# A change to a kernel

A Trainium2 kernel in raw Bass. Each change is traced through the code before it is run; then its result is given, and at the end why.

## The inputs

From the reference program:

~~~python
D_MODEL = 2048
BATCH = 1
SEQ = 256
DEPTH = 1
CTX_LEN = 256
GRID_W = 64
N_DIR = 2
D_MIX = D_MODEL
SSD_WIDTH = D_MIX // 2
GDN_WIDTH = D_MIX - SSD_WIDTH
SSD_HEAD_DIM = 64
SSD_HEADS = SSD_WIDTH // SSD_HEAD_DIM
SSD_GROUPS = 2
SSD_HEADS_PER_GROUP = SSD_HEADS // SSD_GROUPS
SSD_STATE = 128
SSD_CONV_DIM = SSD_WIDTH + 2 * SSD_GROUPS * SSD_STATE
GDN_HEAD_DIM = 128
GDN_HEADS = GDN_WIDTH // GDN_HEAD_DIM
GDN_CONV_DIM = 3 * GDN_WIDTH
CONV_K = 5
CHUNK = 128
EPS = 1e-6
OFF_XBC = D_MIX
OFF_DT = OFF_XBC + SSD_CONV_DIM
OFF_QKV = OFF_DT + N_DIR * SSD_HEADS
OFF_BETA = OFF_QKV + GDN_CONV_DIM
OFF_ALPHA = OFF_BETA + N_DIR * GDN_HEADS
IN_DIM = OFF_ALPHA + N_DIR * GDN_HEADS
DEPTH_2 = 2
ATTN_WIDTH = D_MODEL // 2
CONV_WIDTH = D_MODEL - ATTN_WIDTH
N_HEADS = 8
HEAD_DV = ATTN_WIDTH // N_HEADS
HEAD_DK = HEAD_DV // 2
N_CONV_GROUPS = 8
CONV_K_2 = 3
D_FF = 4 * D_MODEL
NUM_BUCKETS = 32
MAX_DISTANCE = 128
MAX_EXACT = NUM_BUCKETS // 2
Q_BLOCK = 128
NEG = -1e30
def setup_inputs(seed=0):
    out = dict(first_inputs(seed))
    for name, value in second_inputs(seed + 1).items():
        if name != "x":
            out[name + "_2"] = value
    return out
def setup_inputs(seed=0):
    import zlib
    import numpy as np
    out = dict(_drawn_inputs(seed))
    spreads = {}
    factors = {'conv_ssd_b': 4.064,
     'ssd_d': 2.739,
     'gdn_norm_w': 3.864,
     'q_norm_g_2': 7.083,
     'k_norm_g_2': 5.802,
     'lambda_q1_2': 2.673,
     'subln_g_2': 4.763}
    for name, (base, spread) in spreads.items():
        noise = np.random.default_rng([zlib.crc32(name.encode()), seed]).standard_normal(out[name].shape)
        drawn = base * np.exp(spread * noise) if base else spread * noise
        out[name] = jnp.asarray(drawn.astype(out[name].dtype))
    for name, factor in factors.items():
        out[name] = (out[name] * factor).astype(out[name].dtype)
    return out
~~~

## The kernel

This version passes the check below. Parts that the changes do not touch are left out, as marked.

~~~python
import math
import numpy as np
import concourse.bass as bass
from concourse import mybir
from contextlib import ExitStack
F32 = mybir.dt.float32
F32R = mybir.dt.float32r
ACT = mybir.ActivationFunctionType
ALU = mybir.AluOpType
AX = mybir.AxisListType
ds = bass.ds
P = 128
D = 2048
KT = D // P
L = 256
# ... lines 16 to 18 left out
HG = 8
# ... lines 20 to 31 left out
LOG_EXP = "natural_log_exp_and_others"
# ... lines 33 to 145 left out
    def ahead(self, k):
        return Unit(self.c + k, self.i, self.groups)
class Chain:
# ... lines 149 to 151 left out
        self.before, self.per = self.base + self.n, per
# ... lines 153 to 160 left out
    def wait(self, at=None):
        self.eng.wait_ge(self.sem, self.base + self.n if at is None else at)
    def link(self, instruction):
        self.add(instruction)
        self.wait()
def build(nc, stream, x_dram, const_dram, bucket_dram, par_dram, rel_dram, out_dram, scratch):
    ctx = ExitStack()
    with ctx:
# ... lines 169 to 225 left out
        g_M = [put(f"g_M{j}", 8 * P) for j in range(2)]
# ... lines 227 to 230 left out
        g_ke, g_vb, g_r = g_M[0], g_M[1], g_X[:, 4 * P:6 * P]
# ... lines 232 to 279 left out
        psum = [ctx.enter_context(nc.psum_tensor(f"bank{k}", [P, 512], F32)) for k in range(8)]
# ... lines 281 to 292 left out
        names = """ld_par ld_masks ld_rel cols_set c_silu c_ready sq0 sq0_used x_sq x_sq_used ss1 rs1_ready coef_set shift_set
# ... lines 294 to 297 left out
            vn_mm vn_ready s_mm s_ready o_mm osq_ready oss o_rs head_done bc_ready b_turned
# ... lines 299 to 304 left out
        S = {n: sem(n) for n in names}
        def split_act(act, u):
            act.wait_ge(raw_ready[u.raw], (u.turn + 1) * 16)
            if u.frees is not None:
                act.wait_ge(unit_done, u.frees)
            act.copy(w_hi[u.slot][:], raw[u.raw][:]).then_inc(hi_ready, 1)
# ... lines 311 to 348 left out
        def tiles(eng, g, per, body, own=None):
# ... lines 350 to 416 left out
        def _(pool):
# ... lines 418 to 451 left out
            own.link(pool.memset(n_acc[:], 0.0))
# ... lines 453 to 457 left out
            for e in range(2, 1 + 2 * LAYERS):
# ... lines 459 to 465 left out
                with pool.Fori(0, KT - 1) as i:
                    own.begin(i, 2)
                    own.link(squared(i))
                    own.link(pool.tensor_tensor(n_acc[:], n_acc[:], n_sq[:], ALU.add))
# ... lines 470 to 483 left out
        def _(pe):
# ... lines 485 to 550 left out
            def head(i):
                def ahead(j, k0, k1):
                    unit_mm(pe, Unit(U_GDN + 4 + j, i), u_hi3, u_lo3, T if j in (1, 2) else L, part=(k0, k1))
# ... lines 554 to 590 left out
                        for g in (0, 2, 1, 3):
                            r, b = slice(g * B32, (g + 1) * B32), (g % 2) * 4 + c
                            last = mm(psum[6][r, x], g_T32[r, b * B32:(b + 1) * B32], g_X32[r, x], start=True, stop=True)
                        for g in (0, 3):
                            r, o, b = slice(g * B32, (g + 1) * B32), slice((g ^ 1) * B32, (g ^ 1) * B32 + B32), (g % 2) * 4 + c
                            last = mm(psum[5][o, x], g_X32[r, x], g_T32[r, b * B32:(b + 1) * B32],
                                      start=True, stop=True)
                    return last
                def halves64():
                    for c in range(C):
                        for d in range(2):
                            r, o, at = slice(d * 64, d * 64 + 64), slice(64 - d * 64, P - d * 64), (d * 4 + c) * P
                            last = mm(psum[4][r, L + c * 64:L + (c + 1) * 64], g_L[o, at + d * 64:at + d * 64 + 64],
                                      g_U[o, at + 64 - d * 64:at + P - d * 64], start=True, stop=True)
                    return last
                def halves64_new():
                    for c in range(C):
                        for d in range(2):
                            r, at = slice(d * 64, d * 64 + 64), (d * 4 + c) * P + d * 64
                            last = mm(psum[6 + d][r, L + c * 64:L + (c + 1) * 64], g_T[r, at:at + 64], g_X32[r, c * 64:(c + 1) * 64],
                                      start=True, stop=True)
                    return last
                for level in range(1, LEVELS):
                    m = within32(level) if level < PACKED else quarters32() if level == PACKED else halves64()
                    m.then_inc(S["x32_mm"], 1)
                    j, k0, k1 = FILL_X[level]
                    ahead(j, k0, k1 - 1)
                    if level == 2:
                        pe.wait_ge(S["aq_ready"], i + 1)
                        turn(2, kn).then_inc(S["nw_mm"], 1)
                        turn(3, [g_v[:, c * P:(c + 1) * P] for c in range(C)]).then_inc(S["nw_mm"], 1)
                    pe.wait_ge(S["x32_ready"], i * 6 + level)
                    if level == 6:
                        pe.wait_ge(S["ut_ready"], i * 8 + 6)
                    ahead(j, k1 - 1, k1)
                    m = within32_new(level) if level < PACKED else quarters32_new() if level == PACKED else halves64_new()
                    m.then_inc(S["uu_mm"], 1)
                    for j, k0, k1 in FILL_U[level][:-1]:
                        ahead(j, k0, k1)
                    j, k0, k1 = FILL_U[level][-1]
                    ahead(j, k0, k1 - 1)
                    if level < 6:
                        pe.wait_ge(S["ut_ready"], i * 8 + level)
                    if level == 6:
                        pe.wait_ge(S["tok_used"], i + 2)
                    ahead(j, k1 - 1, k1)
                for step in range(4):
                    for d in range(2):
                        c = ORDER[d][step]
                        b = d * 4 + c
                        if step:
                            pe.wait_ge(S["s_ready"], i * 6 + (2 * (step - 1) + d + 2))
                            mm(psum[2 + d][:, P:2 * P], kn[c], g_S[:, d * P:(d + 1) * P], start=True, stop=True
                               ).then_inc(S["ks_mm"], 1)
                        if step >= 2:
                            a = d * 2 + c
                            mm(psum[4][:, c * P:(c + 1) * P], g_S[:, d * P:(d + 1) * P], g_qd[:, a * P:(a + 1) * P],
                               start=(step == 2 and d == 0), stop=False, skip_group_check=True)
                    if step:
                        ahead(3, *FILL_STEP[step][0])
                    for d in range(2):
                        c = ORDER[d][step]
                        b = d * 4 + c
                        if step:
                            pe.wait_ge(S["r_ready"], i * 6 + (2 * (step - 1) + d + 2))
                            r = g_r[:, d * P:(d + 1) * P]
                        else:
                            pe.wait_ge(S["ut_ready"], i * 8 + (6 + d + 1))
                            r = g_vb[:, b * P:(b + 1) * P]
                        mm(psum[6 + d][:, 0:P], g_U[:, b * P:(b + 1) * P], r, start=True, stop=True).then_inc(S["vn_mm"], 1)
                    ahead(3, *FILL_STEP[step][1])
                    for d in range(2):
                        c = ORDER[d][step]
                        b = d * 4 + c
                        pe.wait_ge(S["vn_ready"], i * 8 + (2 * step + d + 1))
                        v = g_vn[:, d * P:(d + 1) * P]
                        if step < 3:
                            mm(psum[2 + d][:, 0:P], g_ke[:, b * P:(b + 1) * P], v, start=True, stop=True).then_inc(S["s_mm"], 1)
                        if step >= 2:
                            a = d * 2 + c
# ... lines 671 to 679 stand in the diff
            leave(pe, 1)
            unit_mm(pe, Unit(U_SSD + 1), u_hi3, u_lo3, T, part=(0, 9))
            pe.wait_ge(S["bc_ready"], 4)
            for g in range(2):
                m = turn(2 + g, [s_bt[:, g * T + c * P:g * T + (c + 1) * P] for c in range(C)])
            for g in range(2):
                m = each(4, [(s_bt[:, g * T + c * P:g * T + (c + 1) * P], s_ct[:, g * L + c * P:g * L + (c + 1) * P])
                             for c in range(2)], at=g * 2 * P)
            m.then_inc(S["b_turned"], 1)
            unit_mm(pe, Unit(U_SSD + 1), u_hi3, u_lo3, T, part=(9, 12))
            def group_sums(g):
                pe.wait_ge(S["grp_sq"], g + 1)
                for k in range(4):
                    m = mm(psum[5][:, 0:L], ONES, s_sq[:, k * L:(k + 1) * L], start=(k == 0), stop=(k == 3))
                m.then_inc(S["grp_ss"], 1)
            for t in range(TS):
                g = t // 4
                x, z = Unit(U_SSD + 2 * t + 1), Unit(U_SSD + min(2 * t + 2, 15))
                pe.wait_ge(S["sw_ready"], t + 1)
                pe.wait_ge(S["bc_tok"], 1)
                for d in range(2):
                    m = each(3 + d, [(s_w[:, d * 8 + e:d * 8 + e + 1].broadcast_to([P, P]), K("tri", d))
                                     for e in range(4)])
                m.then_inc(S["s_rows"], 1)
                pe.wait_ge(S["sx_ready"], t + 1)
                turn(2, [s_x[t % 2][:, c * P:(c + 1) * P] for c in range(C)]).then_inc(S["s_tok"], 1)
                if t + 1 < TS:
                    unit_mm(pe, x, u_hi3, u_lo3, T, part=(0 if t else 12, KT))
                z_begun = 6 if t in (0, TS - 1) else 0
                if z_begun:
                    unit_mm(pe, z, u_hi3, u_lo3, L, part=(0, z_begun))
                if t == 5:
                    pe.wait_ge(S["grp_rs"], 1)
                pe.wait_ge(S["s_de_ready"], t + 1)
                for d in range(2):
                    m = each(5 + d, [(s_btok[:, g * T + c * P:g * T + (c + 1) * P],
                                      s_de[:, (d * 4 + c) * P:(d * 4 + c + 1) * P]) for c in ORDER[d][0:3]])
                m.then_inc(S["st_mm"], 1)
                unit_mm(pe, z, u_hi3, u_lo3, L, part=(z_begun, KT))
                pe.wait_ge(S["s_mc_ready"], t + 1)
                pe.wait_ge(S["h_ready"], t + 2)
                for e in range(2):
                    for c in range(2):
                        o = psum[7][e * 64:e * 64 + 64, c * P:(c + 1) * P]
                        for d in range(2):
                            b = (d * 2 + c) * 2 + e
                            x = s_dt[:, (d * 2 + c) * P + e * 64:(d * 2 + c) * P + e * 64 + 64]
                            mm(o, x, s_M[:, b * P:(b + 1) * P], start=(c == 0 and d == 0), stop=False, skip_group_check=True)
                            at = (d * 3 + ORDER[d].index(c) - 1) * P + e * 64
                            m = mm(o, s_H[:, at:at + 64], s_C[:, b * P:(b + 1) * P], start=False, stop=(d == 1),
                                   skip_group_check=True)
                m.then_inc(S["y_mm"], 1)
                if t == 4:
                    group_sums(0)
            mixed_order = [*range(8, KT), *range(8)]
            quarters = (S["y_ready"], {8: 1, 12: 2, 0: 3, 4: 4})
            unit_mm(pe, Unit(U_WOUT), y_hi3, y_lo3, L, quarters, mixed_order, part=(0, 8))
            group_sums(1)
            unit_mm(pe, Unit(U_WOUT), y_hi3, y_lo3, L, quarters, mixed_order, part=(8, 12))
            unit_mm(pe, Unit(U_WOUT + 1), y_hi3, y_lo3, L, None, mixed_order, part=(0, 8))
            unit_mm(pe, Unit(U_WOUT), y_hi3, y_lo3, L, quarters, mixed_order, part=(12, KT))
            unit_mm(pe, Unit(U_WOUT + 1), y_hi3, y_lo3, L, None, mixed_order, part=(8, KT))
            for j in range(2, 4):
                unit_mm(pe, Unit(U_WOUT + j), y_hi3, y_lo3, L)
            pe.wait_ge(S["turned_ready"], 16)
            def flip(k):
                if k >= 5:
                    pe.wait_ge(S["flip_read"], k - 4)
                mm(psum[2 + k % 5][:], K("flip"), turned[:, k * 512:(k + 1) * 512], start=True, stop=True).then_inc(S["flip_mm"], 1)
            def gate_columns(i):
                pe.wait_ge(S["gate_used"], i * 4 + 4)
                for j in range(4):
                    at = i * 4 + j
                    m = mm(psum[7][:, at:at + 1], gate_acc[:, at * P:(at + 1) * P], ONES[:, 0:1], start=True, stop=True, skip_group_check=True)
                m.then_inc(S["gate_mm"], 1)
            for i in range(KT // 4 - 1):
                for j in range(4):
                    unit_mm(pe, Unit(U_WOUT + 4 + j, i), y_hi3, y_lo3, L)
                    if i < 2 and j % 2:
                        flip(4 * i + j - 1)
# ... lines 760 to 842 left out
                        hi, lo = (a[:, (q % 2) * KT * L:(q % 2 + 1) * KT * L].rearrange("p (k t) -> p k t", t=L)
                                  for a in (a_hi, a_lo))
                    opening = (kind, q) == ("up", 0)
                    if opening:
                        first_normed(Unit(c), 2 + 2 * l)
                        for j in range(1, 4):
                            unit_mm(pe, Unit(c + j), hi, lo, L)
                    with pe.Fori(int(opening), KT // 4) as i:
                        for j in range(4):
                            unit_mm(pe, Unit(c + j, i), hi, lo, L)
                    c += KT
        @block.scalar
        def _(act):
            own = Chain(act, S["act_own"])
            f = act.activation
            def root(out, in_, tmp, scale, last, bias=None):
                own.link(f(tmp, in_, ACT.Ln, bias=EPS_C, scale=scale))
                f(out, tmp, ACT.Exp, bias=ZERO_C if bias is None else bias, scale=-0.5).then_inc(S[last], 1)
            act.dma_start(keep[:], const_dram[:, 0:KEEP]).then_inc(S["ld_par"], 16)
            act.dma_start(pars[:, 0:N_PAR], par_dram).then_inc(S["ld_par"], 16)
            def quarter(a, g, d):
                return d3(a[g * B32:(g + 1) * B32, d * 512:d * 512 + 512], P)[:, :, (g ^ 1) * B32:(g ^ 1) * B32 + B32]
            def padded(u, j, split=True):
                v = u.ahead(j)
                act.wait_ge(unit_done, v.n + 1)
                bank = psum[v.bank]
                m = act.copy(rows4(g_pad[j][:, 2:PADW]), d3(bank[:, 0:L], ROW))
                if j:
                    m = act.copy(g_pad[j][:, PADW:PADW + L], bank[:, L:T])
                m.then_inc(S["pad_ready"], 1)
                if split:
                    split_act(act, v.ahead(2))
            def silu(i, k, j):
                out = (g_q, g_k, g_v)[j]
                act.wait_ge(S["conv_done"], i * 3 + (k * 3 + j + 1))
                m = f(d3(out[:, 0:L], ROW), rows4(g_acc[j][:, 0:264]), ACT.Silu)
                if j:
                    m = f(out[:, L:T], g_acc[j][:, 264:520], ACT.Silu)
                return m
            def squared():
                f(g_X[:, 0:T], g_k[:], ACT.Square)
                f(g_X[:, T:T + L], g_q[:], ACT.Square).then_inc(S["sq_ready"], 1)
            def head(i, more):
                u = Unit(U_GDN, i)
                z = u.ahead(3)
                gate = x_res[:, ds(i * L + HG * L, L)]
                act.wait_ge(unit_done, z.n + 1)
                act.copy(gate, psum[z.bank][:, 0:L])
                act.wait_ge(S["g_ss"], i + 1)
                act.wait_ge(S["head_done"], i + 1)
                own.add(f(g_M[0][:, T:T + L], psum[3][:, 0:L], ACT.Ln, bias=EPS_C))
                own.link(f(g_M[0][:, 0:T], psum[2][:], ACT.Ln, bias=EPS_C))
                f(g_M[0][:, T:T + L], g_M[0][:, T:T + L], ACT.Exp, bias=QS_C, scale=-0.5)
                f(g_M[0][:, 0:T], g_M[0][:, 0:T], ACT.Exp, scale=-0.5).then_inc(S["gr_ready"], 1)
                split_act(act, z.ahead(2))
                act.wait_ge(S["dpre"], i + 1)
                f(g_L[:], g_L[:], ACT.Exp, scale=-1.0)
                f(g_A[:], g_A[:], ACT.Exp)
                f(g_qd[:, 0:L], psum[6][:, 0:L], ACT.Exp)
                f(g_qd[:, L:2 * L], psum[7][:, 0:L], ACT.Exp).then_inc(S["dexp"], 1)
                padded(u.ahead(4), 0)
                for level in range(1, LEVELS):
                    act.wait_ge(S["uu_mm"], i * 6 + level)
                    if level < PACKED:
                        for d in range(2):
                            m = act.copy(half_blocks(g_U32[:, d * P:(d + 1) * P], level, d, "new"),
                                         d3(psum[6][:, d * 64:(d + 1) * 64], 1 << level))
                        m.then_inc(S["ut_ready"], 1)
                    elif level == PACKED:
                        act.wait_ge(S["full_u"], i * 2 + 1)
                        for g in (2, 1, 0, 3):
                            m = act.copy(quarter(g_U, g, g % 2), d3(psum[6][g * B32:(g + 1) * B32, 0:P], B32))
                        m.then_inc(S["ut_ready"], 1)
                        act.wait_ge(S["full_u"], i * 2 + 2)
                        for g in (1, 2):
                            m = act.copy(quarter(g_T, g, 1 - g % 2), d3(psum[5][g * B32:(g + 1) * B32, 0:P], B32))
                        m.then_inc(S["ut_ready"], 1)
                        padded(u.ahead(4), 2, False)
                    else:
                        for d in range(2):
# ... lines 923 to 929 stand in the diff
                        out, kind, bank = ((g_ke, 3, 2), (g_vb, 2, 3))[level - 3]
                        act.wait_ge(S["nw_mm"], i * 2 + (level - 2))
                        for b in range(8):
                            k = kind * 8 + b
                            m = act.mul(out[:, b * P:(b + 1) * P], psum[bank][:, b % 4 * P:(b % 4 + 1) * P], g_w[:, k:k + 1])
                        if level == 4:
                            m.then_inc(S["tok_used"], 1)
                act.wait_ge(S["aq_ready"], i + 1)
                for step in range(4):
                    for d in range(2):
                        act.wait_ge(S["vn_mm"], i * 8 + (2 * step + d + 1))
                        act.copy(g_vn[:, d * P:(d + 1) * P], psum[6 + d][:, 0:P]).then_inc(S["vn_ready"], 1)
# ... lines 942 to 957 stand in the diff
            act.wait_ge(S["cols_set"], 1)
            act.wait_ge(S["ld_par"], 32)
            own.link(f(cs[:], par("c", 0, 2 * KT), ACT.Silu))
            act.copy(d3(c4[:], 4)[:, :, 0:2], d3(cs[:], 2)).then_inc(S["c_silu"], 1)
            for n in range(RAW):
                if n not in NATIVE:
                    split_act(act, Unit(n))
            act.preload_act_table_set(LOG_EXP)
            for k in range(KT):
                if k % 4 == 0:
                    act.wait_ge(ld_x[k // 4], 16)
                if k >= 2:
                    act.wait_ge(S["sq0_used"], k - 1)
                f(xsq[:, (k % 2) * T:(k % 2 + 1) * T], xr[:, k * T:(k + 1) * T], ACT.Square).then_inc(S["sq0"], 1)
            act.wait_ge(S["rel_copy"], 1)
            act.dma_start(scratch[0], by_dist[0:16, :]).then_inc(S["rel_out"], 16)
            def modulation_row(g):
                act.wait_ge(unit_done, 4 * g + 4)
                act.copy(mrow[g % 2][0:4, :], psum[6 + g % 2][0:4, :]).then_inc(S["mrow_ready"], 1)
            def high(k):
                act.wait_ge(S["u_f32"], k + 1)
                act.wait_ge(S["shift_set"], k // 4 + 1)
                for v in range(2):
                    x = slice(k * T + v * L, k * T + (v + 1) * L)
                    m = f(a_hi[:, x], xr[:, x], ACT.Identity, bias=mods[:, 2 * k + v:2 * k + v + 1])
                m.then_inc(S["u_hi"], 1)
            for n in range(RAW, U_SMALL + 2):
                if n not in NATIVE:
                    split_act(act, Unit(n))
                if n == RAW + 2:
                    act.wait_ge(S["ss1"], 1)
                    root(rs1[:], psum[4][:], ln1[:], 1.0 / D, "rs1_ready")
                if n % 4 == 1 and n > 4:
                    modulation_row(n // 4 - 1)
                k = (n - 12) // 8 * 4 + n % 4
                if n >= 12 and n % 8 >= 4:
                    high(k)
            for k in range(KT - 4, KT):
                high(k)
            act.wait_ge(S["sm_lin"], 1)
            split_act(act, Unit(U_SMALL + 2))
            own.link(f(sm_e[:], sm[:], ACT.Abs))
            own.link(f(sm_e[:], sm_e[:], ACT.Exp, scale=-1.0))
            f(gmul[:, 0:1], par("a_log"), ACT.Exp)
            f(sm_e[:], sm_e[:], ACT.Ln, bias=ONE_C).then_inc(S["sm_soft"], 1)
            act.wait_ge(S["sm_mul"], 1)
            f(sm_e[64:96, :], sm[64:96, :], ACT.Exp, scale=-1.0).then_inc(S["sm_beta"], 1)
            act.wait_ge(S["pads_set"], 1)
            act.wait_ge(S["rel_out"], 16)
            padded(Unit(U_GDN), 0)
            act.wait_ge(S["sm_turned"], 1)
            act.copy(tm[:], psum[2][:]).then_inc(S["tm_ready"], 1)
            padded(Unit(U_GDN), 1)
            act.wait_ge(S["sm_cum"], 1)
            f(gexp[:], gcum[:], ACT.Exp)
            f(gdec[:], gtot[:], ACT.Exp)
            f(gend[:], gend[:], ACT.Exp).then_inc(S["sm_exp"], 1)
            padded(Unit(U_GDN), 2)
            silu(0, 0, 0)
            own.link(silu(0, 0, 1))
            act.wait_ge(S["r_ready"], 1)
            squared()
            silu(0, 0, 2)
            act.preload_act_table_set(LOG_EXP)
            for i in range(HG):
                head(i, i < HG - 1)
            leave(act, 1)
            act.wait_ge(S["pads_set"], 2)
            def x_padded(u):
                act.wait_ge(unit_done, u.n + 1)
                bank = psum[u.bank]
                act.copy(rows4(s_pad[:, 2:PADW]), d3(bank[:, 0:L], ROW))
                act.copy(s_pad[:, PADW:PADW + L], bank[:, L:T]).then_inc(S["sx_pad"], 1)
                split_act(act, u.ahead(2))
            def x_silu(i, t):
                act.wait_ge(S["sx_conv"], i * 2 + (t + 1))
                b = par("bias_ssd", i * 2 + t)
                out = s_x[t % 2]
                f(d3(out[:, 0:L], ROW), rows4(s_acc[:, 0:264]), ACT.Silu, bias=b)
                f(out[:, L:T], s_acc[:, 264:520], ACT.Silu, bias=b).then_inc(S["sx_ready"], 1)
            def z_silu(i, t, u):
                act.wait_ge(unit_done, u.n + 1)
                f(x_res[:, ds(i * (2 * L) + t * L, L)], psum[u.bank][:, 0:L], ACT.Silu).then_inc(S["z_ready"], 1)
                if not isinstance(i, int) or i * 2 + t < TS - 1:
                    split_act(act, u.ahead(2))
                    act.preload_act_table_set(LOG_EXP)
            x_padded(Unit(U_SSD))
            for j in range(4):
                b = BC_ORDER[j]
                out = s_bt[:, b * T:(b + 1) * T] if b < 2 else s_ct[:, (b - 2) * L:(b - 1) * L]
                m = f(d3(out[:, 0:L], ROW), rows4(g_acc[j][:, 0:264]), ACT.Silu, bias=par("bias_ssd", 8 + b))
                if b < 2:
                    m = f(out[:, L:T], g_acc[j][:, 264:520], ACT.Silu, bias=par("bias_ssd", 8 + b))
# ... lines 1051 to 1056 left out
            act.preload_act_table_set(LOG_EXP)
# ... lines 1058 to 1060 left out
            def group_root(g):
                act.wait_ge(S["grp_ss"], g + 1)
                root(s_rs[:], psum[5][:, 0:L], s_r[:], 1.0 / 512, "grp_rs")
# ... lines 1064 to 1084 left out
            split_act(act, Unit(U_WOUT + 1))
            act.preload_act_table_set(LOG_EXP)
# ... lines 1087 to 1099 left out
            def projected4(i, also=None):
                for j in range(4):
# ... lines 1102 to 1107 left out
                    split_act(act, u.ahead(2))
# ... lines 1109 to 1120 left out
            def norm_root(e):
                act.wait_ge(S["ss_mm"], e + 1)
                root(n_rs[:], psum[2][:, 0:L], n_ln[:], 1.0 / D, "rs_ready")
# ... lines 1124 to 1131 left out
            for l in range(LAYERS):
                base = U_LAYER + l * N_LAYER
                act.preload_act_table_set(LOG_EXP)
# ... lines 1135 to 1155 left out
                def av_root(i, j):
                    act.wait_ge(S["av_ss"], at(i, j))
                    root(b_or[:], psum[7][:, L:2 * L], b_ol[:], 1.0 / P, "av_rs")
# ... lines 1159 to 1161 left out
                def head(i, j):
                    last = None if isinstance(i, int) and i + j == 0 else (i, j - 1)
                    u = Unit(base + 6 * j, i, 3)
                    for m in range(2):
                        split_act(act, u.ahead(m + 2))
# ... lines 1167 to 1172 left out
                    split_act(act, u.ahead(4))
                    act.wait_ge(S["qk_ss"], at(i, j))
                    root(b_rs[:], psum[2][:], b_rs[:], 1.0 / DK, "rs_qk")
                    if last:
                        av_root(*last)
                    split_act(act, u.ahead(5))
# ... lines 1179 to 1182 left out
                    split_act(act, u.ahead(6))
# ... lines 1184 to 1187 left out
                    split_act(act, u.ahead(7))
# ... lines 1189 to 1191 left out
                with act.Fori(0, KT // 4) as i:
                    for j in range(4):
                        split_act(act, Unit(base + N_IN2 + j + 2, i))
# ... lines 1195 to 1198 left out
                for kind, q in MLP_ORDER:
                    def turn_(i, j):
                        u = Unit(c + j, i)
                        if kind == "up":
                            at = (l * FQ + q) * KT + j + 1
                            split_act(act, u.ahead(2))
# ... lines 1205 to 1207 left out
                        elif not isinstance(i, int) or u.c + i * 4 + 2 < N_SEQ:
                            split_act(act, u.ahead(2))
# ... lines 1210 to 1214 left out
        def _(dve):
            own = Chain(dve, S["dve_own"])
            tt, ts, stt = dve.tensor_tensor, dve.tensor_scalar, dve.scalar_tensor_tensor
            def conv(pad, acc, n, weight):
                own.link(ts(acc[:, 0:n], pad[:, 0:n], weight(0), None, ALU.mult))
                for k in range(1, TAPS):
                    m = stt(acc[:, 0:n], pad[:, k:k + n], weight(k), acc[:, 0:n], ALU.mult, ALU.add)
                    if k < TAPS - 1:
                        own.link(m)
# ... lines 1224 to 1245 left out
            def coefs(p):
# ... lines 1247 to 1250 left out
                own.link(stt(d3(coef[:, 8 * p:8 * p + 8], 2), d3(mods[:, x], 2), 1.0, bc(par("pre", 4 * p, 4), 2),
# ... lines 1252 to 1293 left out
            own.link(tt(gmul[:, 1:2], gmul[:, 0:1], par("mul"), ALU.mult))
# ... lines 1295 to 1304 left out
            own.link(dve.tensor_copy(gtot[:], psum[4][:, 0:192]))
# ... lines 1306 to 1338 left out
            def head(i, more):
# ... lines 1340 to 1351 left out
                tt(g_q[:], g_q[:], g_M[0][:, T:T + L], ALU.mult)
                tt(g_k[:], g_k[:], g_M[0][:, 0:T], ALU.mult).then_inc(S["kn_ready"], 1)
# ... lines 1354 to 1439 left out
                dve.wait_ge(S["o_rs"], i + 1)
                own.link(stt(g_vn[:], psum[4][:, 0:L], par("gdn_norm"), g_M[0][:, L:2 * L], ALU.mult, ALU.mult))
# ... lines 1442 to 1466 left out
            for g in range(2):
                def tile(i, t, more):
# ... lines 1469 to 1517 left out
                    own.link(stt(s_y[:], s_x[t % 2][:, 0:L], par("skip", i * 2 + t), psum[7][:, 0:L], ALU.mult, ALU.add))
# ... lines 1519 to 1530 left out
            own.link(tt(d3(b_s[:, 0:4 * DK], DK), lam[:, 0:8:2], lam[:, 1:8:2], ALU.mult))
# ... lines 1532 to 1536 left out
            with dve.Fori(0, KT // 4) as i:
                own.begin(i, 12)
                for j in range(4):
                    dve.wait_ge(gate_in[j % 2], i * 32 + 16 * (j // 2 + 1))
                    acc = gate_acc[:, ds(i * 512, 512)]
                    for k in range(4):
# ... lines 1543 to 1547 left out
                        if k < 3:
                            own.link(m)
# ... lines 1550 to 1554 left out
            own.link(tt(mods[:, 64:96:2], psum[7][:, 0:KT], par("b_ada", 32, KT), ALU.add))
            own.link(tt(small[:, 0:KT], mods[:, 64:96:2], par("post", 0, KT), ALU.mult))
# ... lines 1557 to 1578 left out
            own.link(tt(small[:, 24:26], small[:, 21:24:2], small[:, 20:24:2], ALU.subtract))
            for l in range(LAYERS):
                own.add(ts(small[:, 24 + l:25 + l], small[:, 24 + l:25 + l], -lam_init(l), None, ALU.add))
            for l in range(LAYERS):
# ... lines 1583 to 1597 left out
                def head(i, j):
# ... lines 1599 to 1639 left out
                    own.link(dve.reciprocal(b_st[:, 8:12], b_st[:, 4:8]))
                    own.add(ts(b_st[:, 9:12:2], b_st[:, 9:12:2], small[:, 24 + l:25 + l], None, ALU.mult))
                    own.add(ts(b_s[:, 0:L], b_s[:, 0:L], b_st[:, 8:9], None, ALU.mult))
                    own.link(ts(b_s[:, L:3 * P], b_s[:, L:3 * P], b_st[:, 10:11], None, ALU.mult))
# ... lines 1644 to 1646 left out
                    own.link(projected(5, b_ci[:]))
                    split_dve(dve, u.ahead(7))
                    w = [par("conv2", i * 6 + ((l * HEADS + j) * 3 + k)) for k in range(3)]
                    own.link(tt(b_cm[:, 2:2 + L], b_gc[:], b_ci[:], ALU.mult))
                    own.link(ts(b_co[:], b_cm[:, 2:2 + L], w[2], None, ALU.mult))
                    own.link(stt(b_co[:], b_cm[:, 1:1 + L], w[1], b_co[:], ALU.mult, ALU.add))
                    own.link(stt(b_co[:], b_cm[:, 0:L], w[0], b_co[:], ALU.mult, ALU.add))
# ... lines 1654 to 1778 left out
~~~

## The check

Each version is built for the chip and then run in the instruction-level simulator with its race detector on. The run must end, and the outputs must be finite and agree with the reference within bounds. A version can fail by a data race, a semaphore race, a deadlock, NaN or inf, wrong values, a read of memory that it has not written, or a refusal by the build. The simulator fills memory that was never written with NaN and refuses most reads of bytes that still belong to an earlier tile.

## Change 1, to the kernel above

~~~diff
--- before.py
+++ after.py
@@ -671,9 +671,10 @@
                             m = mm(psum[4][:, c * P:(c + 1) * P], v, g_A[:, a * P:(a + 1) * P],
                                    start=False, stop=(step == 3), skip_group_check=True)
                 m.then_inc(S["o_mm"], 1)
+                ahead(3, 13, 15)
                 pe.wait_ge(S["osq_ready"], i + 1)
                 mm(psum[5][:, 0:L], ONES, g_X[:, 0:L], start=True, stop=True).then_inc(S["oss"], 1)
-                ahead(3, 13, KT)
+                ahead(3, 15, KT)
             for i in range(HG):
                 head(i)
             unit_mm(pe, Unit(U_SSD), u_hi3, u_lo3, T)
@@ -923,7 +924,6 @@
                             r = slice(d * 64, d * 64 + 64)
                             half = d3(g_U[r, d * 512:d * 512 + 512], P)[:, :, 64 - d * 64:P - d * 64]
                             act.copy(half, d3(psum[6 + d][r, L:2 * L], 64)).then_inc(S["ut_ready"], 1)
-                        split_act(act, u.ahead(8))
                     if level == 2:
                         padded(u.ahead(4), 1)
                     if level in (3, 4):
@@ -942,16 +942,17 @@
                     if more and step in (0, 1):
                         silu(i, 1, 2 * step)
                     if step == 2:
-                        f(gate, gate, ACT.Silu)
+                        split_act(act, u.ahead(8))
                 act.wait_ge(S["o_mm"], i + 1)
                 f(g_X[:, 0:L], psum[4][:, 0:L], ACT.Square).then_inc(S["osq_ready"], 1)
+                f(gate, gate, ACT.Silu)
                 if more:
-                    silu(i, 1, 1)
-                act.preload_act_table_set(LOG_EXP)
+                    own.link(silu(i, 1, 1))
                 act.wait_ge(S["oss"], i + 1)
-                root(g_M[0][:, L:2 * L], psum[5][:, 0:L], g_M[0][:, 0:L], 1.0 / P, "o_rs")
                 if more:
                     squared()
+                act.preload_act_table_set(LOG_EXP)
+                root(g_M[0][:, L:2 * L], psum[5][:, 0:L], g_M[0][:, 0:L], 1.0 / P, "o_rs")
                 if not more:
                     act.wait_ge(S["conv_done"], i * 3 + 4)
                     padded(Unit(U_BC + 3), 0)
~~~

### Trace

1. The diff, in order.
   - PE tail of `head`: `ahead(3, 13, 15)` goes before the `osq_ready` wait, leaving `ahead(3, 15, KT)` after the `oss` matmul (psum[5]).
   - ACT level 6: `split_act(act, u.ahead(8))` leaves.
   - ACT step 2: the same split replaces `f(gate, gate, ACT.Silu)`.
   - ACT tail: the gate Silu follows the Square, `silu(i, 1, 1)` becomes linked, `squared()` goes ahead of `root`, and the table preload lies between them.

2. PE pieces. KT = 2048/128 = 16. The old piece covered k = 13..15; the new ones cover 13, 14 and then 15, each once and in order. Does the final piece still finish the unit? Yes, k = 15 is last. Unit 7's operand was split by `padded(u.ahead(4), 1)`, that is `v.ahead(2)` = 5+2 = 7, at level 2. Nothing new is needed before the `osq_ready` wait, which ACT meets after `o_mm`. `o_mm` is posted before the moved piece.

3. Which splits does ACT make per head? `z.ahead(2)` is unit 5, `padded(..., 0)` gives 6, `padded(..., 1)` gives 7, `padded(..., 2, False)` gives none, then 8. The order 5, 6, 7, 8 is unchanged, so hi_ready counts name the same units. For i = 0, PE uses units 4..7 in this head through `Unit(U_GDN + 4 + j, i)` and unit 8 only in head 1. For i = 3 the same offsets hold. For i = 7, unit 8 is ahead of the closing `padded(Unit(U_BC + 3), 0)`, still in order.

4. Can the later split block? It waits on raw_ready and on `u.frees`. Splits follow a unit by two, so unit 8 would reuse unit 6's slot. Unit 6 is j = 2, filled in the levels, while the steps use only `ahead(3, ...)`. PE is past it by vn_mm at step 2. That wait is met.

5. Can another engine need unit 8's hi half before step 2? The DVE makes low halves (`split_dve`), and its call for unit 8 in this head is in the left-out range 1354 to 1439. If DVE asked for unit 8 before supplying `r_ready` or `s_ready` for steps 1 and 2, a cycle would form: PE's `vn_mm` waits for r_ready and ACT's split waits for that vn_mm. The printed lines do not place that call. This is the main open risk.

6. Gate Silu. The gate is copied at head start from psum[z.bank] and squashed in place by the same engine, with linked ACT operations between. The DVE waits `o_rs` before its printed closing product. That increment sits on root's Exp, later on ACT's strict FIFO queue than the new Silu. A printed earlier reader of gate does not exist.

7. `silu(i, 1, 1)` writes g_k. PE reads g_k through `kn[c]` up to step 3, and ACT has waited `o_mm`, after those. For i = 0 it waits conv_done 5, for i = 3 it waits 14, as before. `squared()` reads g_k: formerly root's linked Ln separated them; now `own.link(silu(...))` waits its own completion. g_q was written at step 0, earlier on the same queue. That read-after-write is covered.

8. `squared()` overwrites g_X[:, 0:768]. PE reads g_X[:, 0:256] for `oss`, and ACT waits `oss` i+1 first. g_r is g_X[:, 512:768], last read by step 3's vn matmul, before o_mm. Both old readers have finished.

9. Does the earlier sq_ready expose psum[5]? Root's Ln now reads psum[5] after sq_ready is posted. PE may begin the next sums, which ACT reads in psum[2] and psum[3], different banks. The printed psum[5] writer, the quarter blocks, comes after `gr_ready` and `dexp` work which sits behind root on ACT. The decay matmuls are left out; psum[4] remains needed by the DVE until after o_rs, so a head_done guard is likely there but is not shown.

10. Root's buffers are g_M[0][:, 0:L] and [:, L:2L]; squared touches neither. The next head rewrites g_M[0] only after `head_done`. Square before LOG_EXP is sound: the preload still stands directly before Ln and Exp. The Trainium skill's ScalarE page says table loads are placed where needed, and every operand is as legal as before.

11. Weighing: printed hazards are covered. The riskiest new access is root's psum[5] read after sq_ready, held by gr_ready and dexp ordering for the printed writer. The unseen DVE split position leaves a deadlock possible, not shown. The forecast leans to a pass.

Verdict before the run: it passes the check (chance of passing: 66 in 100).

### Result

The version passed the check. It also gave the right result on a Trainium2 chip.

## Why change 1 passed

A near version failed with a data race:

~~~text
RaceCondition: Single-core race (core 0)
READ(g_k_98) without proper synchronization with prior op WRITE(g_k_98) which is Activation instruction #178, but this READ is only synchronized with Activation instructions through #176.
Prior Instruction I-15568 : ACT Activation wait:S[conv_done]>=5 out=[dt.float32@g_k_98_set:[[512, 128], [1, 256]]] in=[dt.float32@g_acc1_92_set:[[520, 128], [66, 4], [1, 64]], 0, 1, 0] func=ActivationFunctionType.Silu 
Current Instruction I-15571 : ACT Activation wait:S[oss]>=1 out=[dt.float32@g_X_104_set:[[1024, 128], [1, 512]]] in=[dt.float32@g_k_98_set:[[512, 128], [1, 512]], 0, 1, 0] func=ActivationFunctionType.Square 
~~~

From that version to this one:

~~~diff
--- before.py
+++ after.py
@@ -948,5 +948,5 @@
                 f(gate, gate, ACT.Silu)
                 if more:
-                    silu(i, 1, 1)
+                    own.link(silu(i, 1, 1))
                 act.wait_ge(S["oss"], i + 1)
                 if more:
~~~

The place most easily broken is `squared()` reading `g_k` soon after `silu(i, 1, 1)` writes it. Both run on ScalarE. In the passing kernel the silu came before `root`, whose `own.link` on the Ln waits for that later ACT instruction to complete, so `squared()` behind it was covered. The change puts `squared()` ahead of `root`, so that cover is gone. `own.link(silu(i, 1, 1))` replaces it: `link` adds an increment to the returned instruction, the second Silu for j = 1, and waits for it. ACT's queue is strict FIFO, so the first Silu is complete too.

The near version had a bare `silu(i, 1, 1)`. Its message names the pair: I-15568, the Silu with `wait:S[conv_done]>=5` writing columns 0 to 255 of `g_k` (ACT #178), and I-15571, the Square reading 512 columns of `g_k` into `g_X`, synchronized only through #176. The wait on `oss` did not help, because its chain comes from the `osq_ready` Square, issued before the silu.

The deciding rule is the message's: queue order alone does not order a same-engine write and read. The VectorE page measures the same for a ScalarE accumulator output read as the next op's `scale`; no chip run of this tensor pair without the link is shown.

The overwrite of `g_X` stays behind `act.wait_ge(S["oss"], i + 1)`.

The trace in hindsight. The forecast was right. Step 7 decided it: it named root's linked Ln as the old separator and `own.link(silu(...))` as the new one, and its counts 5 and 14 for `conv_done` recompute. Step 4 rested on slot reuse in left-out lines, though `padded(u.ahead(4), 2, False)` already waits for unit 6 at level 5. Step 5 guessed where the DVE's low-half split stands. Step 7 assumed that `kn` is a view of `g_k`, and step 9 left the decay matmuls' banks open. The pass settles that this version has no deadlock over unit 8 and no reported psum[5] race in the simulator.

To carry over. When an ACT block that reads a tensor is moved ahead of a linked operation, check whether that link was the only completion wait between the tensor's last ACT write and this read, and whether a new one covers it.
